# Parallel attention and state-space layer over prompt and sample tokens

A Trainium2 kernel in Tile, and a series of changes to it. Each change is traced through the code, then its result is given.

The kernel takes 512 prompt tokens and 64 sample tokens (eight sequences of eight) through a normalised input projection, an attention branch, a state-space branch, gates and an output projection. Weights arrive by DMA, are split into F32R high and low parts by ScalarE and VectorE, and feed TensorE matmuls that collect in PSUM. Side work is written as generators in `jobs` and `quick`, which `pump` advances a step at a time. For the state-space branch `dt_job` computes dt, its running decay sums and their exponentials, and `ssd_job` and `ssd_sample` build the decay matrices from them with `lmat` and `mmat`. Tiles of one tag share a fixed number of slots, and tracked reads and writes of each tile, DRAM tiles included, order the engines and the DMAs.

## The inputs

The reference program's inputs, by name, type and shape:

~~~text
x_prompt: float32 [1, 512, 2048]
x_sample: float32 [8, 8, 2048]
cache_k: float32 [1, 8, 128, 8, 64]
cache_v: float32 [1, 8, 128, 8, 64]
state_conv: float32 [1, 8, 3, 6144]
state_ssm: float32 [1, 8, 64, 64, 128]
norm_w: float32 [1, 2048]
w_in: float32 [1, 2048, 19520]
conv_w: float32 [1, 4, 6144]
conv_b: float32 [1, 6144]
dt_bias: float32 [1, 64]
a_log: float32 [1, 64]
d_skip: float32 [1, 64]
ssm_norm_w: float32 [1, 4096]
w_ssm_branch: float32 [1, 4096, 2048]
attn_sinks: float32 [1, 32]
w_attn_branch: float32 [1, 2048, 2048]
w_out: float32 [1, 2048, 2048]
rel_bias: float32 [32, 32]
final_norm_w: float32 [2048]
~~~

## The kernel

This version passes the check below. Parts that the changes do not touch are left out, as marked.

~~~python
import math
from contextlib import ExitStack
import numpy as np
import concourse.bass as bass
import concourse.tile as tile
from concourse import mybir
from concourse._compat import with_exitstack
F32 = mybir.dt.float32
F32R = mybir.dt.float32r
AF = mybir.ActivationFunctionType
ALU = mybir.AluOpType
PSUM = bass.MemoryType.PSUM
P = 128
D = 2048
KT = D // P
NP_TOK = 512
NB = 8
NQ = 8
NS = NB * NQ
T = NP_TOK + NS
TH = T // 2
DI = 4096
H = 64
G = 8
CONV = 6144
HEADS = 32
KVW = 512
WIN = 128
EPS = 1e-6
NEG = -1e30
OFF_XBC = DI
OFF_DT = OFF_XBC + CONV
OFF_Q = OFF_DT + H
OFF_K = OFF_Q + D
OFF_V = OFF_K + KVW
OFF_GA = OFF_V + KVW
OFF_MS = OFF_GA + D
OFF_MA = OFF_MS + D
BL = 383
N_A = 40
FIRST = 6
MIXES = (2, 2, 3, 6)
MIXES_S = (1, 1, 1, 1, 1, 1, 1, 1)
N_E = 14
N_C = 18
N_K = 18
def AP(t, off, dims):
    return bass.AP(t.tensor, t.offset + off, [list(d) for d in dims])
class Weights:
    def __init__(self, nc, pool):
        self.nc, self.pool = nc, pool
    def load(self, src):
        raw = self.pool.tile([P, 8, P], F32, tag="raw", name="raw", bufs=2)
        self.nc.sync.dma_start(out=raw, in_=src)
        return raw
    def split(self, raw, pin=lambda ins: ins):
        nc = self.nc
        wh = self.pool.tile([P, 8, P], F32R, tag="wh", name="wh")
        wl = self.pool.tile([P, 8, P], F32R, tag="wl", name="wl")
        pin(nc.scalar.activation(wh, raw, AF.Copy))
        pin(nc.vector.tensor_tensor(out=wl, in0=raw, in1=wh, op=ALU.subtract))
        return wh, wl
@with_exitstack
def hybrid(ctx, tc, x_prompt, x_sample, cache_k, cache_v, state_conv, state_ssm, norm_w, w_in, conv_w,
# ... lines 65 to 70 left out
    dram = ctx.enter_context(tc.tile_pool(name="dram", bufs=1, space=bass.MemoryType.DRAM))
    pers = ctx.enter_context(tc.tile_pool(name="pers", bufs=1))
    wp = ctx.enter_context(tc.tile_pool(name="wp", bufs=3))
    acts = ctx.enter_context(tc.tile_pool(name="acts", bufs=1))
    pb = ctx.enter_context(tc.tile_pool(name="pb", bufs=4, space=PSUM))
    ms = ExitStack()
    pm = ms.enter_context(tc.tile_pool(name="pm", bufs=2, space=PSUM))
    W = Weights(nc, wp)
    def act_pair(k):
        return (acts.tile([P, T], F32R, tag=f"ah{k}", name=f"ah{k}"),
                acts.tile([P, T], F32R, tag=f"al{k}", name=f"al{k}"))
    def bank(shape=None):
        return pb.tile(shape or [P, 512], F32, tag="bank", name="bank")
    def scratch(shape, name):
        return dram.tile(shape, F32, tag=name, name=name)
    o_d = scratch([D, T], "o_d")
    y_d = scratch([DI, T], "y_d")
    ms_d = scratch([D, T], "ms_d")
    ma_d = scratch([D, T], "ma_d")
    bias_d = scratch([HEADS * P * BL], "bias_d")
    biass_d = scratch([HEADS * 3056 + 64], "biass_d")
    sink_d = scratch([HEADS, 8], "sink_d")
    z_d = scratch([DI, T], "z_d")
    ga_d = scratch([D, T], "ga_d")
    xb_d = scratch([D // 2, TH], "xb_d")
    oh_d = scratch([HEADS * BL], "oh_d")
    ea_d = scratch([H, T], "ea_d")
    acs_d = scratch([H, T], "acs_d")
    e4_d = scratch([H, 4], "e4_d")
    e8_d = scratch([H, 8], "e8_d")
    def pers_tile(shape, name):
        return pers.tile(shape, F32, tag=name, name=name)
    ident = pers_tile([P, P], "ident")
    tri = pers_tile([P, P], "tri")
    stri = pers_tile([64, 64], "stri")
    own = pers_tile([P, 4], "own")
    prm = pers_tile([P, 272], "prm")
    dsk = pers_tile([P, 32], "dsk")
    eps = pers_tile([P, 1], "eps")
    sinkb = pers_tile([P, HEADS], "sinkb")
    sinks_s = pers_tile([P, 4], "sinks_s")
    dt_n = pers_tile([P, 5, H], "dt_n")
    dtd_n = pers_tile([P, 5, H], "dtd_n")
    acs_n = pers_tile([P, 5, H], "acs_n")
    cd_b = pers_tile([P, H, 4], "cd_b")
    dec_s = pers_tile([P, 32, 8], "dec_s")
    ones = pers.tile([P, P], F32R, tag="ones", name="ones")
    sync.dma_start(out=ident, in_=c_ident)
    act.activation(ones, ident, AF.Identity, bias=1.0, scale=0.0)
    vec.memset(eps, EPS)
    def rsqrt(o, tmp, var, rows, pin=lambda ins: ins):
        pin(act.activation(o[:rows], var[:rows], AF.Sqrt))
        pin(vec.reciprocal(o[:rows], o[:rows]))
        vec.scalar_tensor_tensor(out=tmp[:rows], in0=o[:rows], scalar=var[:rows], in1=o[:rows], op0=ALU.mult,
                                 op1=ALU.mult)
        vec.tensor_scalar(out=tmp[:rows], in0=tmp[:rows], scalar1=-0.5, scalar2=1.5, op0=ALU.mult, op1=ALU.add)
        vec.tensor_tensor(out=o[:rows], in0=o[:rows], in1=tmp[:rows], op=ALU.mult)
    xstk = ExitStack()
    xp = xstk.enter_context(tc.tile_pool(name="xp", bufs=1))
    act.activation(eps, ident[:, 0:1], AF.Sqrt)
    vec.memset(eps, EPS)
    xn, sts = {}, {}
    order = (4, 2, 3, 0, 1)
    raws = []
    for b in order:
# ... lines 136 to 139 left out
        xt = xp.tile([P if b < 4 else NS, D], F32, tag=f"x{b}", name=f"x{b}")
# ... lines 141 to 143 left out
    pr = [xp.tile([n, P], F32, tag=f"pr{i}", name=f"pr{i}") for i, n in enumerate((P, 112, 32))]
    cw = conv_w[0].rearrange("i (j p) -> (i j) p", p=P)
    nwr = xp.tile([16, P], F32, tag="nwr", name="nwr")
# ... lines 147 to 151 left out
    def squares(b):
        rows = P if b < 4 else NS
        st = xp.tile([P, 8], F32, tag=f"st{b}", name=f"st{b}")
        junk, junk2 = (xp.tile([P, 1024], F32, tag=t_, name=t_) for t_ in ("junk", "junk2"))
        act.activation(junk[:rows], xn[b][:, :1024], AF.Square, accum_out=st[:rows, 0:1])
        act.activation(junk2[:rows], xn[b][:, 1024:], AF.Square, accum_out=st[:rows, 1:2])
        sts[b] = st
    def normed(b, pin=lambda ins: ins):
        rows = P if b < 4 else NS
        xt, st = xn[b], sts[b]
        pin(vec.tensor_tensor(out=st[:rows, 2:3], in0=st[:rows, 0:1], in1=st[:rows, 1:2], op=ALU.add))
        vec.tensor_scalar(out=st[:rows, 3:4], in0=st[:rows, 2:3], scalar1=1.0 / D, scalar2=EPS, op0=ALU.mult,
                          op1=ALU.add)
        rsqrt(st[:, 4:5], st[:, 5:6], st[:, 3:4], rows, pin)
        for eng, lo, hi in ((vec, 0, 256), (vec, 256, 1024), (pool, 1024, D)):
            eng.tensor_scalar(out=xt[:, lo:hi], in0=xt[:, lo:hi], scalar1=st[:rows, 4:5], scalar2=None, op0=ALU.mult)
    pin = tc.keep_in_program_order
    pp = bank()
    nw_t = xp.tile([P, 16], F32, tag="nw_t", name="nw_t")
# ... lines 171 to 184 left out
    first = []
    def parts_of(dst, src, nw):
        ah, al = dst
        act.activation(ah, src, AF.Identity, scale=nw)
        vec.scalar_tensor_tensor(out=al, in0=src, scalar=nw, in1=ah, op0=ALU.mult, op1=ALU.subtract)
# ... lines 190 to 214 left out
    def open_pools(attention):
        stk = now["stack"] = ExitStack()
        if attention:
            cp = kp = stk.enter_context(tc.tile_pool(name="ap", bufs=N_A))
            now["s"] = stk.enter_context(tc.tile_pool(name="as", bufs=3))
        else:
            kp = stk.enter_context(tc.tile_pool(name="kp", bufs=N_K))
            now["r"] = stk.enter_context(tc.tile_pool(name="rp", bufs=2))
            now["s"] = stk.enter_context(tc.tile_pool(name="sp", bufs=3))
            cp = stk.enter_context(tc.tile_pool(name="cp", bufs=N_C))
        now["c"], now["k"], now["kt"] = cp, kp, "c" if attention else "k"
    def cten(name="c", dt=F32):
        return now["c"].tile([P, T], dt, tag="c", name=name)
    def kten(shape, name="k", dt=F32):
        return now["k"].tile(shape, dt, tag=now["kt"], name=name)
    jobs, quick = [], []
    def pump_one(q):
        while q:
            try:
                next(q[0])
                return True
            except StopIteration:
                q.pop(0)
        return False
    pace = {"rate": 8, "at": 0}
    def pump():
        pump_one(quick)
        pace["at"] += pace["rate"]
        while pace["at"] >= 8:
            pace["at"] -= 8
            pump_one(jobs)
    def drain():
        while quick or jobs:
            pump()
    def wait(n):
        for _ in range(n):
            yield
    def run_main(tiles, had=()):
# ... lines 253 to 257 left out
        def prep(n):
            if n < len(flat) and n not in ready:
                i, c = flat[n]
                ready[n] = W.split(W.load(tiles[i][0][c]))
        def step(n, kk, only=(0, 1)):
# ... lines 263 to 265 left out
            if i not in sums:
                sums[i] = pm.tile([P, 2, 512], F32, tag="ps", name="ps")
# ... lines 268 to 291 left out
    def run_pairs(cols, ops, takes, after=None):
        n = len(cols)
        st = [{} for _ in cols]
        def load(p, *names):
            for x in names if p < n else ():
                c, kh = cols[p] + P * (x in ("A21", "A22")), x in ("A12", "A22")
                t_ = (rs if kh else wp).tile([P, 8, P], F32, tag="rs" if kh else "raw", name="raw",
                                             bufs=5 if kh else 2)
                sync.dma_start(out=t_, in_=win[1024 * kh:1024 * kh + 1024, c:c + P].rearrange("(k p) n -> p k n", p=P))
                st[p][x] = t_
        def sum_(p, x):
            if p >= n:
                return
            s_ = st[p]
            if x in ("S1", "S2"):
                s_[x] = rs.tile([P, 8, P], F32, tag="rs", name="raw", bufs=5)
            else:
                s_[x] = s_["A21" if x == "S3" else "S2"]
            a, b, op = {"S1": ("A21", "A22", ALU.add), "S2": ("S1", "A11", ALU.subtract),
                        "S3": ("A11", "A21", ALU.subtract), "S4": ("A12", "S2", ALU.subtract)}[x]
            vec.tensor_tensor(out=s_[x], in0=s_[a], in1=s_[b], op=op)
        def split(p, i):
            if p < n:
                st[p][i] = W.split(st[p][("A11", "S2", "S1", "S3", "A12", "S4", "A22")[i]])
        def etile(name):
            return ev.tile([P, TH], F32, tag="e", name=name)
# ... lines 318 to 320 left out
            def add(o, b):
                vec.tensor_tensor(out=o, in0=ps, in1=b, op=ALU.add)
                return o
# ... lines 324 to 343 left out
        for p in range(n):
            for i in range(7):
# ... lines 346 to 360 left out
                st[p]["ps", i] = p1.tile([P, 512], F32, tag="ps", name="ps") if i < 4 else st[p]["ps", (0, 2, 3)[i - 4]]
# ... lines 362 to 372 left out
    def in_loads(col):
        v = win[:, col:col + P].rearrange("(c k p) n -> c p k n", p=P, k=8)
        return [v[c] for c in range(2)]
    def sq(t):
        return t.rearrange("p (a b) -> p a b", a=2)
    def bias_job():
        rb, parts_ = ev.tile([P, TH], F32, tag="e", name="rb"), []
        pool.dma_start(out=rb[:32, :HEADS], in_=rel_bias)
        for lo, hi in ((0, TH), (TH, BL)):
            o_, b_ = (ev.tile([P, TH], F32, tag="e", name="x")[:32, :hi - lo] for _ in range(2))
            pool.dma_start(out=o_, in_=c_buckets[:, lo:hi])
            pool.dma_start(out=b_, in_=c_band[:, lo:hi])
            parts_.append((lo, hi, o_, b_))
        yield from wait(8)
        pbk = bank()
        for lo, hi, o_, b_ in parts_:
            ten.matmul(pbk[:32, lo:hi], rb[:32, :HEADS], o_, start=True, stop=True)
            vec.tensor_tensor(out=o_, in0=pbk[:32, lo:hi], in1=b_, op=ALU.add)
            pool.dma_start(out=AP(oh_d, lo, [[BL, HEADS], [1, hi - lo]]), in_=o_)
        yield from wait(16)
        pool.dma_start(out=AP(biass_d, 120, [[3056, 32], [383, 8], [1, 143]]),
                       in_=AP(oh_d, 120, [[BL, 32], [0, 8], [1, 143]]))
        for h in range(0, HEADS, 2):
            yield from wait(56)
            tc.keep_in_program_order(pool.dma_start(
                out=AP(bias_d, h * P * BL, [[P * BL, 2], [BL, P], [1, BL]]),
                in_=AP(oh_d, h * BL, [[BL, 2], [0, P], [1, BL]])))
    kT, vnat = [None] * 4, []
    def take_k(i):
        def f(ps):
            kT[i] = cten("kT")
            act.activation(sq(kT[i]), ps[:, :, :TH], AF.Copy)
            quick.append(knat_job(i))
        return f
# ... lines 407 to 421 left out
    def store_kv(out_p, out_s, cache, tp, ts):
        sync.dma_start(out=out_p[0, 0].rearrange("t h d -> t (h d)"), in_=tp)
        for b in range(NB):
            sync.dma_start(out=out_s[0, b, 120:128].rearrange("t h d -> t (h d)"), in_=ts[8 * b:8 * b + 8])
        quick.append(copy_job(out_s, cache))
    def copy_job(out_s, cache):
        for b in range(0, NB, 2):
            tc.keep_in_program_order(pool.dma_start(
                out=out_s[0, b:b + 2, 0:120].rearrange("b t h d -> b (t h d)"),
                in_=cache[0, b:b + 2, 8:128].rearrange("b t h d -> b (t h d)")))
            yield from wait(12)
    def take_v(i):
        def f(ps):
            vt = cten("vT")
            act.activation(sq(vt), ps[:, :, :TH], AF.Copy)
            quick.append(v_job(i, vt))
        return f
# ... lines 439 to 455 left out
    def take_q(m, t):
        def f(ps):
            for u in range(2):
                qs = qT[m, 2 * t + u] = cten("qs", F32R)
                me, other = slice(64 * u, 64 * u + 64), slice(64 - 64 * u, 128 - 64 * u)
                act.activation(sq(qs)[me], ps[me, :, :TH], AF.Copy, scale=0.125)
                vec.scalar_tensor_tensor(out=sq(qs)[other], in0=ps[me, :, :TH], scalar=0.125, in1=sq(qs)[me],
                                         op0=ALU.mult, op1=ALU.subtract)
            q0 = q_s[m, t] = now["s"].tile([P, NS], F32, tag="qs", name="q0", bufs=8)
            act.activation(q0, ps[:, 1, 512 - TH:TH], AF.Copy, scale=0.125)
            if t == 3:
                jobs.append(attn_job(m))
        return f
    def attn_job(m):
# ... lines 470 to 476 left out
        for hf in range(2):
# ... lines 478 to 484 left out
            ks.append((kh, kl))
        yield from wait(4)
        def scores(blk):
            lo = 128 if blk == 0 else 0
            mx = stat(8, "mx")
# ... lines 490 to 511 left out
            for h in range(8):
                j, i = divmod(h, 2)
                act.activation(sc[j][:, i, lo:256], sc[j][:, i, lo:256], AF.Exp, bias=nm[:, h:h + 1],
                               accum_out=sm[:, h:h + 1])
            yield from wait(3)
            vec.tensor_tensor(out=sm, in0=sm, in1=es, op=ALU.add)
            vec.reciprocal(sm, sm)
            for h in range(8):
                j, i = divmod(h, 2)
                vec.tensor_scalar(out=sc[j][:, i, lo:256], in0=sc[j][:, i, lo:256], scalar1=sm[:, h:h + 1],
                                  scalar2=None, op0=ALU.mult)
            yield from wait(6)
            pts = {}
            kbs = [1] if blk == 0 else [0, 1]
            for hf in range(2):
                for kb in kbs:
# ... lines 528 to 534 left out
                    yield
            yield from wait(2)
            po = bank()
            for kb in kbs:
# ... lines 539 to 559 left out
    def sample_attn(m, oT):
# ... lines 561 to 568 left out
        pool.memset(qb, 0.0)
        yield from wait(4)
        for h in range(8):
            hf = h // 4
            vec.tensor_copy(qb[64 * hf:64 * hf + 64, :, 8 * h:8 * h + 8],
                            q_s[m, h // 2][64 * (h % 2):64 * (h % 2) + 64].rearrange("p (b q) -> p b q", q=8))
        for hb in range(2):
# ... lines 576 to 580 left out
            kcT.append(t_)
            yield from wait(2)
        bs = kten([P, 136], "bs")
        for b2 in range(2):
# ... lines 585 to 611 left out
        for i in range(4):
# ... lines 613 to 619 left out
            pn.append(t_)
        yield from wait(6)
        p1, p2 = bank(), bank()
        for i in range(4):
# ... lines 624 to 627 left out
        vec.tensor_copy(pw[:64], p2[:64])
        yield from wait(2)
        po = bank([P, NB, 64])
        for b in range(NB):
# ... lines 632 to 641 left out
    def take_dt(ps):
        dtT = cten("dtT")
        bt = now["s"].tile([H, 2], F32, tag="bt", name="bt", bufs=1)
        sync.dma_start(out=bt[:, 0:1], in_=dt_bias.rearrange("a h -> h a"))
        sync.dma_start(out=bt[:, 1:2], in_=a_log.rearrange("a h -> h a"))
        act.activation(sq(dtT)[:H], ps[:H, :, :TH], AF.Identity, bias=bt[:, 0:1])
        quick.append(dt_job(dtT, bt))
    def dt_job(dtT, bt):
        x_, s, s2, p_, rst = (t[:H] for t in (dtT, cten("s"), cten("s2"), cten("p"), cten("rst")))
        sync.dma_start(out=rst, in_=c_reset)
        act.activation(s, x_, AF.Abs)
        act.activation(s, s, AF.Exp, scale=-1.0)
        tc.keep_in_program_order(act.activation(bt[:, 1:2], bt[:, 1:2], AF.Exp))
        vec.tensor_scalar(out=p_, in0=s, scalar1=2.0, scalar2=None, op0=ALU.add)
        vec.reciprocal(p_, p_)
        vec.tensor_tensor(out=s, in0=s, in1=p_, op=ALU.mult)
        vec.tensor_tensor(out=s2, in0=s, in1=s, op=ALU.mult)
        vec.tensor_scalar(out=p_, in0=s2, scalar1=2.0 / 17.0, scalar2=None, op0=ALU.mult)
        for n in (15, 13, 11, 9, 7, 5, 3):
            vec.scalar_tensor_tensor(out=p_, in0=p_, scalar=2.0 / n, in1=s2, op0=ALU.add, op1=ALU.mult)
        vec.scalar_tensor_tensor(out=p_, in0=p_, scalar=2.0, in1=s, op0=ALU.add, op1=ALU.mult)
        vec.scalar_tensor_tensor(out=x_, in0=x_, scalar=0.0, in1=p_, op0=ALU.max, op1=ALU.add)
        yield
        vec.tensor_scalar(out=s, in0=x_, scalar1=bt[:, 1:2], scalar2=-1.0, op0=ALU.mult, op1=ALU.mult)
        vec.tensor_tensor_scan(out=s2, data0=rst, data1=s, initial=0.0, op0=ALU.mult, op1=ALU.add)
        sync.dma_start(out=acs_d, in_=s2)
        act.activation(p_, s2, AF.Exp)
        sync.dma_start(out=ea_d, in_=p_)
        e4 = now["s"].tile([H, 4], F32, tag="e4", name="e4", bufs=1)
        e8 = now["s"].tile([H, 8], F32, tag="e8", name="e8", bufs=1)
        vec.tensor_copy(e4, p_[:, 0:512].rearrange("p (c l) -> p c l", l=P)[:, :, P - 1])
        vec.tensor_copy(e8, p_[:, 512:T].rearrange("p (b q) -> p b q", q=8)[:, :, 7])
        sync.dma_start(out=e4_d, in_=e4)
        sync.dma_start(out=e8_d, in_=e8)
        for lo, hi, n in ((0, 512, P), (512, T, 8)):
            v = s2[:, lo:hi].rearrange("p (c l) -> p c l", l=n)
            o = s[:, lo:hi].rearrange("p (c l) -> p c l", l=n)
            vec.tensor_tensor(out=o, in0=v[:, :, n - 1:n].to_broadcast([H, (hi - lo) // n, n]), in1=v,
                              op=ALU.subtract)
        act.activation(s, s, AF.Exp)
        vec.tensor_tensor(out=s, in0=s, in1=x_, op=ALU.mult)
        yield from wait(14)
        for srcT, dst in ((x_, dt_n), (s, dtd_n), (s2, acs_n)):
            ps = bank()
            for b in range(4):
                ten.transpose(ps[:, b * H:(b + 1) * H], srcT[:, b * P:(b + 1) * P], ident[:H, :H])
            ten.transpose(ps[:NS, 4 * H:5 * H], srcT[:, 512:T], ident[:H, :H])
            vec.tensor_copy(dst[:, 0:4, :], ps[:, 0:4 * H].rearrange("p (b h) -> p b h", h=H))
            vec.tensor_copy(dst[:NS, 4, :], ps[:NS, 4 * H:5 * H])
            yield
        sync.dma_start(out=cd_b, in_=AP(e4_d, 0, [[0, P], [1, 4 * H]]))
        eb = kten([P, 512], "eb")
        sync.dma_start(out=eb, in_=AP(e8_d, 0, [[0, P], [1, 8 * H]]))
        for hf in range(2):
            pl = slice(64 * hf, 64 * hf + 64)
            pool.tensor_copy(dec_s[pl], eb[pl].rearrange("p (t h b) -> p t h b", h=2, b=8)[:, :, hf, :])
        yield
    xc = {}
    def take_conv(j):
        def f(ps):
            raw = now["r"].tile([P, 604], F32, tag="raw", name="craw")
            tail = raw[:, 515:603].rearrange("p (b e) -> p b e", e=11)
            hs = now["s"].tile([24, P], F32, tag="hs", name="hs", bufs=2)
            sync.dma_start(out=hs, in_=state_conv[0, :, :, j * P:(j + 1) * P].rearrange("b i c -> (b i) c"))
            pool.memset(raw[:, 0:3], 0.0)
            act.activation(raw[:, 3:3 + TH], ps[:, 0, :TH], AF.Copy)
            act.activation(raw[:, 3 + TH:515], ps[:, 1, :512 - TH], AF.Copy)
            act.activation(tail[:, :, 3:11], ps[:, 1, 512 - TH:TH].rearrange("p (b q) -> p b q", q=8), AF.Copy)
            xc[j] = cten("xc")
            quick.append(conv_job(j, raw, tail, hs))
        return f
    def conv_job(j, raw, tail, hs):
        yield from wait(2)
        pt = bank()
        ten.transpose(pt[:, :24], hs, ident[:24, :24])
        act.activation(tail[:, :, 0:3], pt[:, :24].rearrange("p (b i) -> p b i", i=3), AF.Copy)
        g27 = now["s"].tile([P, 27], F32, tag="g27", name="g27", bufs=2)
        pool.tensor_copy(g27[:, 0:3], raw[:, 512:515])
        pool.tensor_copy(g27[:, 3:27].rearrange("p (b i) -> p b i", i=3), tail[:, :, 8:11])
        acc = now["r"].tile([P, 604], F32, tag="cacc", name="cacc")
# ... lines 722 to 726 left out
        act.activation(xc[j][:, 512:T].rearrange("p (b q) -> p b q", q=8),
                       acc[:, 515:603].rearrange("p (b e) -> p b e", e=11)[:, :, 0:8], AF.Silu)
        yield from wait(2)
        pt = bank()
        ten.transpose(pt[:27, :P], g27, ident)
        co = now["s"].tile([27, P], F32, tag="co", name="co", bufs=2)
# ... lines 733 to 736 left out
    def pairs_mm(po, xl, mt, n):
        rows = xl.shape[0]
        for t in range(4):
            for hf in range(2):
                h = 2 * t + hf
                ten.matmul(po[64 * hf:64 * hf + 64, t, :n], xl[:, h * 64:h * 64 + 64], mt[h // 4][:rows, h % 4, :n],
                           start=True, stop=True)
    def head_rows(t_, ea, g, c0, n):
        for hf in range(2):
            sync.dma_start(out=t_[64 * hf:64 * hf + 64], in_=AP(ea, (8 * g + hf) * T + c0, [[0, 64], [2 * T, 4], [1, n]]))
    def lmat(g, c0, n, blk, rows):
        out = []
        for q in range(2):
            l_ = kten([P, 4, P], "L")
            sync.dma_start(out=l_[:rows, :, :n], in_=AP(acs_d, (8 * g + 4 * q) * T + c0, [[0, rows], [T, 4], [1, n]]))
            for i in range(4):
                h = 8 * g + 4 * q + i
                vec.tensor_scalar(out=l_[:rows, i, :n], in0=l_[:rows, i, :n], scalar1=acs_n[:rows, blk, h:h + 1],
                                  scalar2=0.0, op0=ALU.subtract, op1=ALU.min)
            act.activation(l_[:rows, :, :n], l_[:rows, :, :n], AF.Exp)
            out.append(l_)
        return out
    def mmat(ls, cb, n, rows):
        for l_ in ls:
            vec.tensor_tensor(out=l_[:rows, :, :n], in0=l_[:rows, :, :n],
                              in1=cb.unsqueeze(1).to_broadcast([rows, 4, n]), op=ALU.mult)
    def ssd_job(g):
        xs = [xc[4 * g + t] for t in range(4)]
        bT, cT = xc[32 + g], xc[40 + g]
        ls = lmat(g, 0, P, 0, P)
        yield from wait(6)
        ps = bank([P, 4, P])
        for c in range(4):
            ten.matmul(ps[:, c, :], bT[:, c * P:(c + 1) * P], cT[:, c * P:(c + 1) * P], start=True, stop=True)
        cb = kten([P, 4, P], "cb")
        vec.tensor_tensor(out=cb, in0=ps, in1=tri.unsqueeze(1).to_broadcast([P, 4, P]), op=ALU.mult)
        yield
        ps = bank([P, 4, P])
# ... lines 775 to 778 left out
        vec.tensor_tensor(out=bl, in0=ps, in1=bh, op=ALU.subtract)
        yield from wait(3)
        st = None
        for c in range(4):
# ... lines 783 to 795 left out
            if c:
# ... lines 797 to 799 left out
                for t in range(4):
                    ten.matmul(po[:, t, :], st[:, t * P:(t + 1) * P], cT[:, cs], start=True, stop=True)
            yield from wait(3)
            ps = bank()
            for i, (x_, y_) in enumerate(((bh, xh), (bl, xh), (bh, xl))):
# ... lines 805 to 812 left out
            st = sn
            yield from wait(2)
            pd = bank([P, 4, P])
            pairs_mm(pd, xd, ls, P)
# ... lines 817 to 824 left out
            for t in range(4):
                vec.scalar_tensor_tensor(out=xs[t][:, cs], in0=xs[t][:, cs], scalar=dsk[:, 4 * g + t:4 * g + t + 1],
                                         in1=src[:, t, :], op0=ALU.mult, op1=ALU.add)
            yield from wait(2)
        ps = bank([P, 4, P])
        for t in range(4):
# ... lines 831 to 833 left out
        sync.dma_start(out=ssm_prompt[0, 0, 8 * g:8 * g + 8].rearrange("(t h) p n -> (h p) t n", h=2), in_=so)
        yield from wait(2)
        zs = [cten("zs") for _ in range(4)]
        for t in range(4):
# ... lines 838 to 841 left out
        for t in range(4):
            vec.tensor_tensor(out=xs[t], in0=xs[t], in1=zs[t], op=ALU.mult)
            dst = tot if t == 0 else sqr
            pool.tensor_tensor(out=dst, in0=xs[t], in1=xs[t], op=ALU.mult)
            if t:
                pool.tensor_tensor(out=tot, in0=tot, in1=sqr, op=ALU.add)
            yield from wait(3)
        th = cten("th", F32R)
        tl = cten("tl", F32R)
        act.activation(th, tot, AF.Copy)
        pool.tensor_tensor(out=tl, in0=tot, in1=th, op=ALU.subtract)
        yield from wait(8)
        for s in range(2):
            ps = bank()
            for i, t_ in enumerate((th, tl)):
                ten.matmul(ps[:, :TH], ones, t_[:, s * TH:(s + 1) * TH], start=i == 0, stop=i == 1)
            act.activation(sqr[:, s * TH:(s + 1) * TH], ps[:, :TH], AF.Sqrt, bias=eps, scale=1.0 / 512)
        vec.reciprocal(sqr, sqr)
        yield
        for t in range(4):
            j = 4 * g + t
            vec.scalar_tensor_tensor(out=xs[t], in0=xs[t], scalar=prm[:, 240 + j:241 + j], in1=sqr, op0=ALU.mult,
                                     op1=ALU.mult)
            sync.dma_start(out=y_d[j * P:(j + 1) * P, :], in_=xs[t])
        yield
    def parts(dst, src, q, high, low):
        for c in high:
            act.activation(dst[32 * c:32 * c + 32], src, AF.Copy)
        for c in low:
            vec.tensor_tensor(out=dst[32 * c:32 * c + 32], in0=src, in1=dst[32 * q:32 * q + 32], op=ALU.subtract)
    def ssd_sample(g, xs, bT, cT):
        bs_, cs_ = bT[:, 512:T], cT[:, 512:T]
        ls = lmat(g, 512, NS, 4, NS)
        sview = state_ssm[0].rearrange("b h p n -> b (h p) n")
        oview = ssm_sample[0].rearrange("b h p n -> b (h p) n")
        def state_load(b):
            s_ = kten([P, 4, P], "s0")
            sync.dma_start(out=s_, in_=sview[b, 512 * g:512 * g + 512].rearrange("(t p) n -> p t n", p=P))
            return s_
        nxt = [state_load(0), state_load(1)]
        ps = bank()
        ten.matmul(ps[:NS, :NS], bs_, cs_, start=True, stop=True)
        ten.transpose(ps[:NS, P:2 * P], bs_, ident)
        cb = now["s"].tile([NS, NS], F32, tag="cbs", name="cbs", bufs=1)
        vec.tensor_tensor(out=cb, in0=ps[:NS, :NS], in1=stri, op=ALU.mult)
        bb = []
        for q in range(2):
            bq = now["s"].tile([P, P], F32R, tag=f"bq{q}", name="bq", bufs=1)
            parts(bq, ps[32 * q:32 * q + 32, P:2 * P], q, (q, q + 2), (1 - q, 3 - q))
            t_ = kten([P, 4, P], "bb", F32R)
            pool.tensor_tensor(out=t_, in0=bq.unsqueeze(1).to_broadcast([P, 4, P]),
                               in1=own.unsqueeze(2).to_broadcast([P, 4, P]), op=ALU.mult)
            bb.append(t_)
        cpad = kten([P, NB, 32], "cpad")
        pool.memset(cpad, 0.0)
        pool.tensor_copy(cpad[:, :, 0:8], cs_.rearrange("p (b q) -> p b q", q=8))
        yield
        px = bank()
        for t in range(4):
            ten.transpose(px[:NS, t * P:(t + 1) * P], xs[t][:, 512:T], ident)
        xd, xe = kten([P, 512], "xd"), kten([P, 512], "xe")
        for o_, w_ in ((xe, dtd_n), (xd, dt_n)):
            vec.tensor_tensor(out=o_[:NS].rearrange("p (h d) -> p h d", d=64),
                              in0=px[:NS].rearrange("p (h d) -> p h d", d=64),
                              in1=w_[:NS, 4, 8 * g:8 * g + 8].unsqueeze(2).to_broadcast([NS, 8, 64]), op=ALU.mult)
        xr = []
        for q in range(2):
            x_ = kten([P, 512], "xr", F32R)
            parts(x_, xe[32 * q:32 * q + 32], q, (0, 1), (2, 3))
            xr.append(x_)
        mmat(ls, cb, NS, NS)
        yield from wait(2)
        ea = kten([P, 4, NS], "eas")
        head_rows(ea, ea_d, g, 512, NS)
        for hb in range(2):
            pyo = bank()
            for b2 in range(2):
                sts, sTs = nxt, []
                b0 = 4 * hb + 2 * b2
                if b0 < 6:
                    nxt = [state_load(b0 + 2), state_load(b0 + 3)]
                for i in range(2):
                    ps = bank([P, 4, P])
                    for t in range(4):
                        ten.transpose(ps[:, t, :], sts[i][:, t, :], ident)
                    sT = kten([P, 512], "sT")
                    act.activation(sT, ps.rearrange("p t n -> p (t n)"), AF.Copy)
                    sTs.append(sT)
                    yield
                for u in range(2):
                    ps = bank([P, 2, 2, P])
                    for v in range(2):
                        t = 2 * u + v
                        ten.matmul(ps[:, v], xr[hb][:, t * P:(t + 1) * P], bb[hb][:, 2 * b2:2 * b2 + 2, :],
                                   start=True, stop=True)
                    for v in range(2):
                        t = 2 * u + v
                        for i in range(2):
                            b = 4 * hb + 2 * b2 + i
                            vec.scalar_tensor_tensor(out=sts[i][:, t, :], in0=sts[i][:, t, :],
                                                     scalar=dec_s[:, 4 * g + t, b:b + 1], in1=ps[:, v, i, :],
                                                     op0=ALU.mult, op1=ALU.add)
                    yield
                for i in range(2):
                    bl = 2 * b2 + i
                    ten.matmul(pyo[32 * bl:32 * bl + 32, :], cpad[:, 4 * hb + bl, :], sTs[i], start=True, stop=True,
                               tile_position=(0, 32 * bl))
                yield
                for i in range(2):
                    b = 4 * hb + 2 * b2 + i
                    sync.dma_start(out=oview[b, 512 * g:512 * g + 512].rearrange("(t p) n -> p t n", p=P), in_=sts[i])
            yo = kten([P, 512], "yo")
            act.activation(yo, pyo, AF.Copy)
            yield from wait(2)
            ps = bank([P, 4, P])
            for t in range(4):
                ten.transpose(ps[:, t, :], yo[:, t * P:(t + 1) * P], ident)
            for t in range(4):
                v = ea[:, t, 32 * hb:32 * hb + 32].rearrange("p (b q) -> p b q", q=8)
                vec.tensor_tensor(out=v, in0=ps[:, t, :].rearrange("p (b q) -> p b q", q=32)[:, :, 0:8], in1=v,
                                  op=ALU.mult)
            yield
        pd = bank([P, 4, P])
        pairs_mm(pd, xd[:NS], ls, NS)
        vec.tensor_tensor(out=ea, in0=pd[:, :, :NS], in1=ea, op=ALU.add)
        for t in range(4):
            vec.scalar_tensor_tensor(out=xs[t][:, 512:T], in0=xs[t][:, 512:T],
                                     scalar=dsk[:, 4 * g + t:4 * g + t + 1], in1=ea[:, t, :], op0=ALU.mult,
                                     op1=ALU.add)
        yield
    def take_mix(dst, n):
        def f(ps):
            t_ = cten("mix")
            act.activation(sq(t_), ps[:, :, :TH], AF.Sigmoid)
            sync.dma_start(out=dst[n * P:(n + 1) * P, :], in_=t_)
        return f
    def m_in(col, take):
        return (in_loads(col), hx, take)
    def gate_out(func, dst, n):
        def f(j, src, t_):
            act.activation(t_, src, func)
            act.dma_start(out=dst[n * P:(n + 1) * P, j * TH:(j + 1) * TH], in_=t_)
        return f
    def by_halves(f):
        def g(ps):
            for j in range(2):
                f(j, ps[:, j, :TH], ev.tile([P, TH], F32, tag="e", name="o"))
        return g
    def m_q(m):
        return [m_in(OFF_Q + (4 * m + t) * P, take_q(m, t)) for t in range(4)]
    hx = [[[hb[k // 8][j][k % 8][part] for j in range(2)] for part in range(2)] for k in range(KT)]
    stk = ExitStack()
    tx, rs, ev = (stk.enter_context(tc.tile_pool(name=n_, bufs=b_, reuse_waits="tile"))
# ... lines 995 to 997 left out
    def tpair(tag):
        return [tx.tile([P, TH], F32R, tag=tag + c, name=tag + c) for c in "hl"]
    def split_half(dst, src):
        act.activation(dst[0], src, AF.Copy)
        vec.tensor_tensor(out=dst[1], in0=src, in1=dst[0], op=ALU.subtract)
        return dst
    def sums_job():
        yield from wait(36)
        for k in range(8):
            x = {}
            for i, j in ((0, 0), (0, 1), (1, 1), (1, 0)):
                x[i, j] = ev.tile([P, TH], F32, tag="e", name="x")
# ... lines 1010 to 1026 left out
    p1 = ms.enter_context(tc.tile_pool(name="p1", bufs=4, space=PSUM, reuse_waits="tile"))
# ... lines 1028 to 1033 left out
    def b12_again(i):
        if i == 1:
            for k in range(8):
                back.append(ev.tile([P, TH], F32, tag="e", name="x"))
                sync.dma_start(out=back[k], in_=xb_d[k * P:(k + 1) * P, :])
        elif i == 2:
            for k in range(8):
                split_half(b12[k], back[k])
# ... lines 1042 to 1045 left out
    pm = ctx.enter_context(tc.tile_pool(name="pm", bufs=2, space=PSUM, reuse_waits="tile"))
    open_pools(True)
    def stat(n, name):
        return now["s"].tile([P, n], F32, tag=name, name=name)
# ... lines 1050 to 1058 left out
    sk = now["s"].tile([HEADS, 1], F32, tag="sk", name="sk", bufs=1)
    pool.dma_start(out=sk, in_=sinks.rearrange("a h -> h a"))
    sk8 = now["s"].tile([HEADS, 8], F32, tag="sk8", name="sk8", bufs=1)
# ... lines 1062 to 1077 left out
    def last_x(g):
        f = take_conv(4 * g + 3)
        def h(ps):
            f(ps)
            jobs.append(ssd_job(g))
        return h
# ... lines 1084 to 1092 left out
    def load_act(src, k, make=None):
        stg = make("stg") if make else gp.tile([P, T], F32, tag="stg", name="stg")
        sync.dma_start(out=stg, in_=src[k * P:(k + 1) * P, :])
        return stg
    def split_acts(loads, spans=((0, TH), (TH, T))):
        out = []
        for k, get in enumerate(loads):
            stg = get()
            ah, al = act_pair(k)
            act.activation(ah, stg, AF.Copy)
            vec.tensor_tensor(out=al, in0=stg, in1=ah, op=ALU.subtract)
            out.append([[t_[:, lo:hi] for lo, hi in spans] for t_ in (ah, al)])
        return out
    early = {}
    def stage_job():
        for k in range(8):
            early[k] = load_act(o_d, k, cten)
            yield
    def staged_job(f):
        def h(ps):
            f(ps)
            quick.append(stage_job())
        return h
# ... lines 1116 to 1121 left out
    res = {}
    def rows_of(lo, hi, xp_, xs_):
        return xp_[0, lo:hi, :] if lo < NP_TOK else xs_.rearrange("b q d -> (b q) d")
    def res_job(pool_, which):
        for b in which:
            lo, hi = toks[b]
            res[b] = pool_.tile([hi - lo, D], F32, tag=f"res{b}", name=f"res{b}")
        for b in which:
            for q in range(2):
                qs = slice(1024 * q, 1024 * q + 1024)
                sync.dma_start(out=res[b][:, qs], in_=rows_of(*toks[b], x_prompt, x_sample)[:, qs])
                yield from wait(8)
    oa = split_acts(staged)
    now["stack"].close()
    xq = ctx.enter_context(tc.tile_pool(name="xq", bufs=1))
    fw = xq.tile([P, D], F32, tag="fw", name="fw")
    fin = ExitStack()
    gp = fin.enter_context(tc.tile_pool(name="gp", bufs=4))
    mp = fin.enter_context(tc.tile_pool(name="mp", bufs=1))
    def w_loads(w, r0, col):
        v = w[r0:r0 + D, col:col + P].rearrange("(c k p) n -> c p k n", p=P, k=8)
        return [v[c] for c in range(2)]
    mrg = [mp.tile([P, T], F32, tag=f"mrg{n}", name=f"mrg{n}") for n in range(KT)]
    def gate(src, n, add):
        def f(ps):
            sg = gp.tile([P, T], F32, tag="sg", name="sg")
            sync.dma_start(out=sg, in_=src[n * P:(n + 1) * P, :])
            if not add:
                vec.tensor_tensor(out=sq(mrg[n]), in0=ps[:, :, :TH], in1=sq(sg), op=ALU.mult)
            else:
                vec.tensor_tensor(out=sq(sg), in0=ps[:, :, :TH], in1=sq(sg), op=ALU.mult)
                vec.tensor_tensor(out=mrg[n], in0=mrg[n], in1=sg, op=ALU.add)
        return f
# ... lines 1155 to 1167 left out
    ep = ctx.enter_context(tc.tile_pool(name="ep", bufs=1))
    e2 = ctx.enter_context(tc.tile_pool(name="e2", bufs=2))
    quick.append(res_job(ep, (3, 4)))
    fss = ep.tile([P, 5, 8], F32, tag="fss", name="fss")
    vec.memset(fss, 1.0)
    def take_out(s, n):
        def f(ps):
            w_ = spans[s][1] - spans[s][0]
            t_ = e2.tile([P, w_], F32, tag="ot", name="ot")
            act.activation(t_, ps[:, 0, :w_], AF.Copy)
            quick.append(out_job(s, n, t_))
        return f
    def out_job(s, n, t_):
# ... lines 1181 to 1193 left out
        for i, (b, rows, lo) in enumerate(mine):
            junk = e2.tile([P, 512], F32, tag="junk", name="junk")
# ... lines 1196 to 1205 left out
        var, o, tmp = (e2.tile([P, m], F32, tag=t_ + str(m), name=t_, bufs=1) for t_ in ("fvar", "finv", "ftmp"))
# ... lines 1207 to 1214 left out
    def store_job(mine, o, s):
        yield from wait(32 * (1 - s))
        for i, (b, rows, lo) in enumerate(mine):
            dst = rows_of(*toks[b], y_prompt, y_sample)
            for q, (c0, c1) in enumerate(((0, 512), (512, 1024), (1024, D))):
                x_ = res[b][:, c0:c1]
                if q % 2 == 0:
                    vec.tensor_scalar(out=x_, in0=x_, scalar1=o[:rows, i:i + 1], scalar2=None, op0=ALU.mult)
                else:
                    act.activation(x_, x_, AF.Copy, scale=o[:rows, i:i + 1])
                pin(sync.dma_start(out=dst[:, c0:c1], in_=x_))
                yield from wait(20 * (1 - s))
    run_main([(w_loads(w_out[0], 0, n * P), [[a[s] for a in k] for k in ma], take_out(s, n)) for s in range(2) for n in range(KT)])
    drain()
_INS = ['x_prompt', 'x_sample', 'cache_k', 'cache_v', 'state_conv', 'state_ssm', 'norm_w', 'w_in', 'conv_w',
        'conv_b', 'dt_bias', 'a_log', 'd_skip', 'ssm_norm_w', 'w_ssm_branch', 'attn_sinks', 'w_attn_branch',
        'w_out', 'rel_bias', 'final_norm_w']
_OUTS = [(1, 512, 2048), (8, 8, 2048), (1, 1, 128, 8, 64), (1, 1, 128, 8, 64), (1, 1, 3, 6144),
# ... lines 1233 to 1254 left out
def kernel(**inputs):
# ... lines 1256 to 1262 left out
    for name, a in given.items():
        arrays[f"in_{name}_dram"] = a
        args.append(nc.dram_tensor(f"in_{name}_dram", a.shape, mybir.dt.from_np(a.dtype), kind="ExternalInput").ap())
    for i, shape in enumerate(_OUTS):
        args.append(nc.dram_tensor(f"out_{i}_dram", shape, F32, kind="ExternalOutput").ap())
# ... lines 1268 to 1272 left out
~~~

## The check

Each version is built for the chip and then run in the instruction-level simulator with its race detector on. The run must end, and the outputs must be finite and agree with the reference within bounds. A version can fail by a data race (a PSUM bank conflict among them), a semaphore race, a deadlock, NaN or inf, wrong values, a read of memory that it has not written, or a refusal by the build. The simulator fills memory that was never written with NaN and refuses most reads of bytes that still belong to an earlier tile. Tile gives a tile its slot at its first write; tiles of one tag take their slots in the order in which the code first writes them, while other ready work may be reordered; a deadlock over slots is found when the kernel is built.

## Change 1, to the kernel above

~~~diff
--- before.py
+++ after.py
@@ -95,9 +95,10 @@
     xb_d = scratch([D // 2, TH], "xb_d")
     oh_d = scratch([HEADS * BL], "oh_d")
     ea_d = scratch([H, T], "ea_d")
-    acs_d = scratch([H, T], "acs_d")
+    nacs_d = scratch([H, T], "nacs_d")
     e4_d = scratch([H, 4], "e4_d")
     e8_d = scratch([H, 8], "e8_d")
+    rms_d = scratch([G, 2, T], "rms_d")
     def pers_tile(shape, name):
         return pers.tile(shape, F32, tag=name, name=name)
     ident = pers_tile([P, P], "ident")
@@ -111,7 +112,7 @@
     sinks_s = pers_tile([P, 4], "sinks_s")
     dt_n = pers_tile([P, 5, H], "dt_n")
     dtd_n = pers_tile([P, 5, H], "dtd_n")
-    acs_n = pers_tile([P, 5, H], "acs_n")
+    nacs_n = pers_tile([P, 5, H], "nacs_n")
     cd_b = pers_tile([P, H, 4], "cd_b")
     dec_s = pers_tile([P, 32, 8], "dec_s")
     ones = pers.tile([P, P], F32R, tag="ones", name="ones")
@@ -662,10 +663,10 @@
         vec.scalar_tensor_tensor(out=p_, in0=p_, scalar=2.0, in1=s, op0=ALU.add, op1=ALU.mult)
         vec.scalar_tensor_tensor(out=x_, in0=x_, scalar=0.0, in1=p_, op0=ALU.max, op1=ALU.add)
         yield
-        vec.tensor_scalar(out=s, in0=x_, scalar1=bt[:, 1:2], scalar2=-1.0, op0=ALU.mult, op1=ALU.mult)
+        vec.tensor_scalar(out=s, in0=x_, scalar1=bt[:, 1:2], scalar2=None, op0=ALU.mult)
         vec.tensor_tensor_scan(out=s2, data0=rst, data1=s, initial=0.0, op0=ALU.mult, op1=ALU.add)
-        sync.dma_start(out=acs_d, in_=s2)
-        act.activation(p_, s2, AF.Exp)
+        sync.dma_start(out=nacs_d, in_=s2)
+        act.activation(p_, s2, AF.Exp, scale=-1.0)
         sync.dma_start(out=ea_d, in_=p_)
         e4 = now["s"].tile([H, 4], F32, tag="e4", name="e4", bufs=1)
         e8 = now["s"].tile([H, 8], F32, tag="e8", name="e8", bufs=1)
@@ -676,12 +677,12 @@
         for lo, hi, n in ((0, 512, P), (512, T, 8)):
             v = s2[:, lo:hi].rearrange("p (c l) -> p c l", l=n)
             o = s[:, lo:hi].rearrange("p (c l) -> p c l", l=n)
-            vec.tensor_tensor(out=o, in0=v[:, :, n - 1:n].to_broadcast([H, (hi - lo) // n, n]), in1=v,
+            vec.tensor_tensor(out=o, in0=v, in1=v[:, :, n - 1:n].to_broadcast([H, (hi - lo) // n, n]),
                               op=ALU.subtract)
         act.activation(s, s, AF.Exp)
         vec.tensor_tensor(out=s, in0=s, in1=x_, op=ALU.mult)
         yield from wait(14)
-        for srcT, dst in ((x_, dt_n), (s, dtd_n), (s2, acs_n)):
+        for srcT, dst in ((x_, dt_n), (s, dtd_n), (s2, nacs_n)):
             ps = bank()
             for b in range(4):
                 ten.transpose(ps[:, b * H:(b + 1) * H], srcT[:, b * P:(b + 1) * P], ident[:H, :H])
@@ -748,12 +749,13 @@
         out = []
         for q in range(2):
             l_ = kten([P, 4, P], "L")
-            sync.dma_start(out=l_[:rows, :, :n], in_=AP(acs_d, (8 * g + 4 * q) * T + c0, [[0, rows], [T, 4], [1, n]]))
+            sync.dma_start(out=l_[:rows, :, :n], in_=AP(nacs_d, (8 * g + 4 * q) * T + c0, [[0, rows], [T, 4], [1, n]]))
+            h = 8 * g + 4 * q
+            vec.tensor_tensor(out=l_[:rows, :, :n], in0=l_[:rows, :, :n],
+                              in1=nacs_n[:rows, blk, h:h + 4].unsqueeze(2).to_broadcast([rows, 4, n]), op=ALU.max)
             for i in range(4):
-                h = 8 * g + 4 * q + i
-                vec.tensor_scalar(out=l_[:rows, i, :n], in0=l_[:rows, i, :n], scalar1=acs_n[:rows, blk, h:h + 1],
-                                  scalar2=0.0, op0=ALU.subtract, op1=ALU.min)
-            act.activation(l_[:rows, :, :n], l_[:rows, :, :n], AF.Exp)
+                act.activation(l_[:rows, i, :n], l_[:rows, i, :n], AF.Exp, scale=-1.0,
+                               bias=nacs_n[:rows, blk, h + i:h + i + 1])
             out.append(l_)
         return out
     def mmat(ls, cb, n, rows):
~~~

The change stores the running sum of decay with its sign flipped, as nacs_d and nacs_n, adapts dt_job, rebuilds lmat around a maximum and a biased Exp, and adds the DRAM tile rms_d. Two things are to be checked: whether lmat's exponent still equals the old difference clamped at zero for each head, and whether every other result of dt_job taken from s or s2 keeps its old value.

In `lmat` the DMA puts `nacs_d` of column token l into every row, and `nacs_n[:rows, blk, h:h + 4]` supplies the value of row token r for four heads. `op=ALU.max` leaves max(n_l, n_r). Each activation then applies `scale=-1.0` and `bias=nacs_n[:rows, blk, h + i:h + i + 1]`, which the Trainium skill's page "ScalarE: Activation LUTs" describes as one fused multiply-add ahead of the function. The exponent is n_r - max(n_l, n_r), which is min(n_r - n_l, 0). With n = -acs this is min(acs_l - acs_r, 0) for head h + i.

In `dt_job` the scan is linear in `data1=s` and begins at `initial=0.0`, so dropping the factor -1.0 negates `s2` in all 576 columns. `p_` takes `scale=-1.0`, so `ea_d`, `e4` and `e8` still come from exp(acs). The subtraction with `in0=v` gives n_l - n_last, equal to acs_last - acs_l and never above zero. `x_` is untouched, so `dt_n` and `dtd_n` keep their values, and `nacs_n` receives the flipped sum that `lmat` expects.

Verdict: it passes the check.

Result: the version passed the check.

## Change 2, on top of change 1

~~~diff
--- before.py
+++ after.py
@@ -677,7 +677,7 @@
         for lo, hi, n in ((0, 512, P), (512, T, 8)):
             v = s2[:, lo:hi].rearrange("p (c l) -> p c l", l=n)
             o = s[:, lo:hi].rearrange("p (c l) -> p c l", l=n)
-            vec.tensor_tensor(out=o, in0=v, in1=v[:, :, n - 1:n].to_broadcast([H, (hi - lo) // n, n]),
+            vec.tensor_tensor(out=o, in0=v[:, :, n - 1:n].to_broadcast([H, (hi - lo) // n, n]), in1=v,
                               op=ALU.subtract)
         act.activation(s, s, AF.Exp)
         vec.tensor_tensor(out=s, in0=s, in1=x_, op=ALU.mult)
@@ -857,9 +857,16 @@
             ps = bank()
             for i, t_ in enumerate((th, tl)):
                 ten.matmul(ps[:, :TH], ones, t_[:, s * TH:(s + 1) * TH], start=i == 0, stop=i == 1)
-            act.activation(sqr[:, s * TH:(s + 1) * TH], ps[:, :TH], AF.Sqrt, bias=eps, scale=1.0 / 512)
-        vec.reciprocal(sqr, sqr)
-        yield
+            act.activation(sqr[0:1, s * TH:(s + 1) * TH], ps[0:1, :TH], AF.Copy)
+        act.dma_start(out=rms_d[g, 0:1, :], in_=sqr[0:1, :])
+        rt = now["s"].tile([NS, 9], F32, tag="rt", name="rt", bufs=1)
+        act.dma_start(out=rt, in_=rms_d[g, 0].rearrange("(a b) -> a b", b=9))
+        yield from wait(6)
+        act.activation(rt, rt, AF.Sqrt, bias=eps[:NS], scale=1.0 / 512)
+        vec.reciprocal(rt, rt)
+        act.dma_start(out=rms_d[g, 1].rearrange("(a b) -> a b", b=9), in_=rt)
+        act.dma_start(out=sqr, in_=AP(rms_d[g, 1], 0, [[0, P], [1, T]]))
+        yield from wait(6)
         for t in range(4):
             j = 4 * g + t
             vec.scalar_tensor_tensor(out=xs[t], in0=xs[t], scalar=prm[:, 240 + j:241 + j], in1=sqr, op0=ALU.mult,
~~~

The change swaps the operands of dt_job's subtraction and computes the group norm's inverse root on a [64, 9] tile rt, passed through rms_d and broadcast back into sqr. Two things are to be checked: whether the difference in s has the sign that dtd_n needs, given what s2 holds, and whether each transfer through rms_d reads only what the one before it has finished writing.

In the version it starts from, `vec.tensor_scalar(out=s, in0=x_, scalar1=bt[:, 1:2], scalar2=None, op0=ALU.mult)` gives the positive step dt·exp(a_log), so `s2` rises from every reset. The decay from token l to the chunk's end has the exponent s2_l - s2_last. With the broadcast last entry as `in0` and `in1=v`, `s` receives s2_last - s2_l, zero or more, a sum of 127 steps at the first token of a 128-token chunk.

`act.activation(s, s, AF.Exp)` applies no clamp. The fp32 range ends near exp(88.7), and with softplus of zero at 0.69 a head whose exp(a_log) is 2 passes it after 65 steps. Exp writes infinities into `s`, and the product with `x_` would pass them to `dtd_n`.

The transfers hold: each read of `rms_d[g, 0]` or `rms_d[g, 1]` depends on the tracked write of that row, and 64 rows of 9 are the 576 tokens. They stand in `ssd_job`, which works from what `dt_job` left, so the infinity comes first.

Verdict: it produces NaN or inf.

Result: the version produced NaN or inf.

~~~text
NonfiniteError: dt.float32@s_8462_set:[[576, 64], [1, 576]]_acted has 2246 nonfinite elements, 6.092664930555555%
~~~

## Change 3, to the kernel above

This one passes the check and is taken as given; a later change starts from it.

~~~diff
--- before.py
+++ after.py
@@ -758,8 +758,8 @@
         return out
     def mmat(ls, cb, n, rows):
         for l_ in ls:
-            vec.tensor_tensor(out=l_[:rows, :, :n], in0=l_[:rows, :, :n],
-                              in1=cb.unsqueeze(1).to_broadcast([rows, 4, n]), op=ALU.mult)
+            vec.scalar_tensor_tensor(out=l_[:rows, :, :n], in0=l_[:rows, :, :n], scalar=1.0,
+                                     in1=cb.unsqueeze(1).to_broadcast([rows, 4, n]), op0=ALU.min, op1=ALU.mult)
     def ssd_job(g):
         xs = [xc[4 * g + t] for t in range(4)]
         bT, cT = xc[32 + g], xc[40 + g]
~~~

## Change 4, on top of change 1

~~~diff
--- before.py
+++ after.py
@@ -857,9 +857,16 @@
             ps = bank()
             for i, t_ in enumerate((th, tl)):
                 ten.matmul(ps[:, :TH], ones, t_[:, s * TH:(s + 1) * TH], start=i == 0, stop=i == 1)
-            act.activation(sqr[:, s * TH:(s + 1) * TH], ps[:, :TH], AF.Sqrt, bias=eps, scale=1.0 / 512)
-        vec.reciprocal(sqr, sqr)
-        yield
+            act.activation(sqr[0:1, s * TH:(s + 1) * TH], ps[0:1, :TH], AF.Copy)
+        act.dma_start(out=rms_d[g, 0:1, :], in_=sqr[0:1, :])
+        rt = now["s"].tile([NS, 9], F32, tag="rt", name="rt", bufs=1)
+        act.dma_start(out=rt, in_=rms_d[g, 0].rearrange("(a b) -> a b", b=9))
+        yield from wait(6)
+        act.activation(rt, rt, AF.Sqrt, bias=eps[:NS], scale=1.0 / 512)
+        vec.reciprocal(rt, rt)
+        act.dma_start(out=rms_d[g, 1].rearrange("(a b) -> a b", b=9), in_=rt)
+        act.dma_start(out=sqr, in_=AP(rms_d[g, 1], 0, [[0, P], [1, T]]))
+        yield from wait(6)
         for t in range(4):
             j = 4 * g + t
             vec.scalar_tensor_tensor(out=xs[t], in0=xs[t], scalar=prm[:, 240 + j:241 + j], in1=sqr, op0=ALU.mult,
~~~

The change copies one row of the group's sums to rms_d, computes the inverse root on a [64, 9] tile rt, and broadcasts the result through rms_d back into sqr. Two things are to be checked: whether every read of rms_d, including the one through AP, is ordered after the write it depends on, and whether the reshape through rt returns each token's value to its own column on all partitions.

Four DMAs are issued from ScalarE: row 0 of `sqr` to `rms_d[g, 0:1, :]`, that row into `rt`, `rt` to `rms_d[g, 1]`, and that row into `sqr`. The Trainium skill's page "DMA: Bandwidth & Descriptors" says one queue does not order such a pair; only the completion semaphore does. `rms_d` is a tile of the `dram` pool, so each read waits on the tracked write before it. `AP` keeps `t.tensor` and starts at element (2g + 1)·576 for 576 elements, exactly the row just stored. Between the two halves, `rt` is loaded, rooted, inverted and stored in dependence order, and the last DMA fills `sqr` only after the first has read it.

The stationary operand `ones` makes every row of `ps` the same sum, so row 0 carries all the data. 64 times 9 is 576, and `rt[a, b]` is token 9a + b in both `"(a b) -> a b"` views. Sqrt and reciprocal act per element. `[[0, P], [1, T]]` then gives token t to column t of all 128 partitions.

Verdict: it passes the check.

Result: the version passed the check.

## Change 5, on top of change 3

~~~diff
--- before.py
+++ after.py
@@ -749,10 +749,9 @@
         for q in range(2):
             l_ = kten([P, 4, P], "L")
             sync.dma_start(out=l_[:rows, :, :n], in_=AP(acs_d, (8 * g + 4 * q) * T + c0, [[0, rows], [T, 4], [1, n]]))
-            for i in range(4):
-                h = 8 * g + 4 * q + i
-                vec.tensor_scalar(out=l_[:rows, i, :n], in0=l_[:rows, i, :n], scalar1=acs_n[:rows, blk, h:h + 1],
-                                  scalar2=0.0, op0=ALU.subtract, op1=ALU.min)
+            h = 8 * g + 4 * q
+            vec.tensor_tensor(out=l_[:rows, :, :n], in0=l_[:rows, :, :n],
+                              in1=acs_n[:rows, blk, h:h + 4].unsqueeze(2).to_broadcast([rows, 4, n]), op=ALU.subtract)
             act.activation(l_[:rows, :, :n], l_[:rows, :, :n], AF.Exp)
             out.append(l_)
         return out
~~~

The change replaces lmat's per-head subtraction and clamp at zero with one broadcast subtraction per L tile, leaving the bound to the minimum in mmat. Two things are to be checked: whether any positive exponent, however large, becomes a finite entry that cb cancels before a matmul reads L, and whether the broadcast of acs_n over four heads subtracts the same value from each row and head as before.

The DMA fills `l_` with `acs_d` of column token l, and `acs_n` holds the value of row token r. The running sum falls along a chunk, so for l < r the difference is positive: the steps from l + 1 to r, as many as 127 in a prompt chunk. The new `vec.tensor_tensor` has only `op=ALU.subtract`, and `act.activation(l_[:rows, :, :n], l_[:rows, :, :n], AF.Exp)` takes the difference raw. The fp32 range ends near exp(88.7). With softplus of zero at 0.69, a head whose exp(a_log) is 2 passes it after 65 steps, so Exp stores infinities in the L tile. The minimum in `mmat` comes only afterwards. In arithmetic alone nothing would be lost, since min(inf, 1.0) is 1.0 and a zero of `cb` cancels it; the check's rule against NaN and inf is what breaks.

The broadcast holds: `acs_n[:rows, blk, h:h + 4].unsqueeze(2)` repeats the value of row r and head h + i over all n columns, the value that `scalar1=acs_n[:rows, blk, h:h + 1]` supplied per head.

Verdict: it produces NaN or inf.

Result: the version produced NaN or inf.

~~~text
NonfiniteError: dt.float32@L_14622_set:[[512, 128], [1, 512]]_acted has 374 nonfinite elements, 0.5706787109375%
~~~
